# A change to a kernel

A Trainium2 kernel in Tile for eight cores. Each change is traced through the code before it is run; then its result is given, and at the end why.

## The inputs

From the reference program:

~~~python
D_MODEL = 1024
BATCH = 1
SEQ = 256
DEPTH = 1
N_MIXERS = 3
N_LAYERS_A = len(range(0, DEPTH, N_MIXERS))
N_LAYERS_B = len(range(1, DEPTH, N_MIXERS))
N_LAYERS_C = len(range(2, DEPTH, N_MIXERS))
DEEPNORM_ALPHA = (2.0 * DEPTH) ** 0.25
DEEPNORM_BETA = (8.0 * DEPTH) ** -0.25
LN_EPS = 1e-5
A_HEADS = 8
A_HEAD_DIM = D_MODEL // A_HEADS
MOBA_BLOCK = 256
MOBA_TOPK = 3
MOBA_Q_CHUNK = 16
REL_BUCKETS = 32
REL_MAX_DIST = 128
B_GROUPS = 8
B_WIDTH = 2 * D_MODEL
B_CHUNK = 128
C_HEADS = 4
C_KEY_DIM = D_MODEL // 2
C_VAL_DIM = D_MODEL
C_DK = C_KEY_DIM // C_HEADS
C_DV = C_VAL_DIM // C_HEADS
C_GATE_RANK = 16
C_GATE_NORMALIZER = 16.0
C_CHUNK = 64
C_IN_WIDTH = 2 * C_KEY_DIM + 2 * C_VAL_DIM + C_GATE_RANK
N_EXPERTS = 32
TOP_K = 4
D_EXPERT = D_MODEL
SWIGLU_LIMIT = 7.0
SWIGLU_ALPHA = 1.702
MOE_ROW_BLOCK = 128
kernel_name = "hybrid_moba_gmlp_gla_moe_deepnorm"
_drawn_inputs = setup_float32
def setup_float32(seed: int = 0) -> dict:
    key = jax.random.key(0)
    ks = jax.random.split(key, 23)
    f32 = jnp.float32
    D = D_MODEL
    def nrm(k, shape, scale):
        return jax.random.normal(k, shape, f32) * scale
    return {
        "x": nrm(ks[0], (BATCH, SEQ, D), 1.0),
        "rel_bias": nrm(ks[1], (REL_BUCKETS, A_HEADS), 0.5),
        "a_w_in": nrm(ks[2], (N_LAYERS_A, D, 3 * D), D ** -0.5),
        "a_w_out": nrm(ks[3], (N_LAYERS_A, D, D), D ** -0.5 * DEEPNORM_BETA),
        "b_w_in": nrm(ks[4], (N_LAYERS_B, D, 2 * B_WIDTH), D ** -0.5),
        "b_ln_g": 1.0 + nrm(ks[5], (N_LAYERS_B, B_WIDTH), 0.02),
        "b_ln_b": nrm(ks[6], (N_LAYERS_B, B_WIDTH), 0.02),
        "b_w_s": nrm(ks[7], (N_LAYERS_B, B_GROUPS, B_CHUNK, B_CHUNK), B_CHUNK ** -0.5),
        "b_b_s": 1.0 + nrm(ks[8], (N_LAYERS_B, B_GROUPS, B_CHUNK), 0.02),
        "b_w_out": nrm(ks[9], (N_LAYERS_B, B_WIDTH, D), B_WIDTH ** -0.5 * DEEPNORM_BETA),
        "c_w_in": nrm(ks[10], (N_LAYERS_C, D, C_IN_WIDTH), D ** -0.5),
        "c_w_gk_up": nrm(ks[11], (N_LAYERS_C, C_GATE_RANK, C_KEY_DIM), C_GATE_RANK ** -0.5),
        "c_b_gk": nrm(ks[12], (N_LAYERS_C, C_KEY_DIM), 0.1),
        "c_norm_g": 1.0 + nrm(ks[13], (N_LAYERS_C, C_DV), 0.02),
        "c_w_out": nrm(ks[14], (N_LAYERS_C, C_VAL_DIM, D), C_VAL_DIM ** -0.5 * DEEPNORM_BETA),
        "ln_g": 1.0 + nrm(ks[15], (DEPTH, 2, D), 0.02),
        "ln_b": nrm(ks[16], (DEPTH, 2, D), 0.02),
        "moe_w_router": nrm(ks[17], (DEPTH, D, N_EXPERTS), D ** -0.5),
        "moe_b_router": nrm(ks[18], (DEPTH, N_EXPERTS), 0.01),
        "moe_w_gate_up": nrm(ks[19], (DEPTH, N_EXPERTS, D, 2 * D_EXPERT), D ** -0.5),
        "moe_b_gate_up": nrm(ks[20], (DEPTH, N_EXPERTS, 2 * D_EXPERT), 0.01),
        "moe_w_down": nrm(ks[21], (DEPTH, N_EXPERTS, D_EXPERT, D), D_EXPERT ** -0.5 * DEEPNORM_BETA),
        "moe_b_down": nrm(ks[22], (DEPTH, N_EXPERTS, D), 0.01),
    }
def setup_float32(seed=0):
    import zlib
    import numpy as np
    out = dict(_drawn_inputs(seed))
    spreads = {}
    factors = {'moe_b_router': 3.173, 'moe_b_gate_up': 8.0, 'moe_b_down': 8.0}
    for name, (base, spread) in spreads.items():
        noise = np.random.default_rng([zlib.crc32(name.encode()), seed]).standard_normal(out[name].shape)
        drawn = base * np.exp(spread * noise) if base else spread * noise
        out[name] = __import__('jax').numpy.asarray(drawn.astype(out[name].dtype))
    for name, factor in factors.items():
        out[name] = (out[name] * factor).astype(out[name].dtype)
    return out
def setup_inputs():
    return {k: jnp.asarray(v).astype(jnp.bfloat16) for k, v in setup_float32(0).items()}
~~~

## The kernel

This version passes the check below.

~~~python
import math
import numpy as np
import concourse.bass as bass
import concourse.tile as tile
from concourse import mybir
F32 = mybir.dt.float32
BF = mybir.dt.bfloat16
ALU = mybir.AluOpType
ACTF = mybir.ActivationFunctionType
AX = mybir.AxisListType
ALL8 = ("core_a", "core_b", "hbm")
ALPHA = 2.0 ** 0.25
EPS = 1e-5
C = 64
NE = 4
NBUF = 13
def input_shard_spec():
    return {
        "rel_bias": (None, ALL8),
        "a_w_in": (None, "hbm", None),
        "a_w_out": (None, ALL8, None),
        "moe_w_gate_up": (None, ALL8, None, None),
        "moe_b_gate_up": (None, ALL8, None),
        "moe_w_down": (None, ALL8, None, None),
        "moe_b_down": (None, ALL8, None),
    }
def _bucket(n):
    if n < 16:
        return max(n, 0)
    v = np.float32(np.log(np.float32(n) / np.float32(16))) / np.float32(math.log(8.0)) * np.float32(16)
    return min(16 + int(v), 31)
def _onehot():
    oh = np.zeros((33, 384), np.float32)
    for u in range(383):
        n = 255 - u
        if n >= 0:
            oh[_bucket(n), u] = 1
        else:
            oh[32, u] = -1e30
    return oh
def kernel(tc, ins, outs):
    nc = tc.nc
    import ml_dtypes
    from contextlib import ExitStack
    from concourse.libnrt import PhysicalAddress, get_dma_mask_from_physical, logical_to_physical_core_id
    out = outs[0]
    ohdram = nc.inline_tensor(_onehot().astype(ml_dtypes.bfloat16), name="kohot")
    V, A, T, G, SP = nc.vector, nc.scalar, nc.tensor, nc.gpsimd, nc.sync
    es = ExitStack()
    with es:
        es.enter_context(tc.manual_schedule())
        const = es.enter_context(tc.sbuf_pool(name="const", bufs=1))
        shr = es.enter_context(tc.sbuf_pool(name="shr", bufs=1))
        small = es.enter_context(tc.sbuf_pool(name="small", bufs=1))
        wpool = es.enter_context(tc.sbuf_pool(name="wp", bufs=NBUF))
        gqs = const.tile([128, 128], F32, name="gqs")
        sel = const.tile([128, 2, 32], BF, name="sel")
        iota_t = const.tile([128, 256], BF, name="iota")
        qsel = const.tile([4, 128], BF, name="qsel")
        fold = const.tile([128, 48], F32, name="fold")
        ident_t = const.tile([128, 128], BF, name="ident")
        flip_t = const.tile([128, 128], BF, name="flip")
        upper_t = const.tile([128, 128], BF, name="upper")
        ones_t = const.tile([128, 128], BF, name="ones")
        eps2 = const.tile([128, 2], F32, name="eps2")
        mh = const.tile([128, 1], F32, name="mh")
        scr = const.tile([128, 1], F32, name="scr")
        r1 = shr.tile([128, 2, 1024], BF, name="r1")
        HX = 1088
        hx = shr.tile([128, 2, HX], BF, name="hx")
        r3 = [shr.tile([128, 2, 256], BF, name=f"r3{q}") for q in range(4)]
        og = shr.tile([128, 8, 256], BF, name="og")
        rqk = shr.tile([128, 2, 256], BF, name="rqk")
        rv = shr.tile([128, 2, 128], BF, name="rv")
        cc = es.enter_context(tc.collective(
            replica_groups=[list(range(8))],
            shared_outs=[r1[:], hx[:], og[:], rqk[:], rv[:]] + [r[:] for r in r3], sems=9))
        s1, s2, s4, s5, s6 = cc.sems[:5]
        s3 = cc.sems[5:]
        pa = ExitStack()
        att = pa.enter_context(tc.sbuf_pool(name="att", bufs=1))
        rb = small.tile([33, 1], BF, name="rb")
        oh = att.tile([33, 384], BF, name="oh")
        wout = att.tile([128, 1024], BF, name="wout")
        wr = small.tile([128, 4, 2, 32], BF, name="wr")
        V.memset(ones_t[:], 1.0)
        V.memset(rb[32:33, :], 1.0)
        SP.dma_start(out=wout[:], in_=ins["a_w_out"][0])
        A.dma_start(out=rb[0:32, :], in_=ins["rel_bias"][:, :])
        A.dma_start(out=oh[:], in_=ohdram[:, :])
        G.affine_select(ident_t[:], ones_t[:], pattern=[[1, 128]], compare_op=ALU.is_equal, fill=0.0, base=0,
                        channel_multiplier=-1)
        G.affine_select(flip_t[:], ones_t[:], pattern=[[1, 128]], compare_op=ALU.is_equal, fill=0.0, base=-127,
                        channel_multiplier=1)
        G.affine_select(upper_t[:], ones_t[:], pattern=[[1, 128]], compare_op=ALU.is_gt, fill=0.0, base=0,
                        channel_multiplier=-1)
        ident = ident_t[:]
        V.memset(eps2[:, 0:1], 0.0)
        V.memset(eps2[:, 1:2], EPS)
        V.memset(mh[:], -0.5)
        bd = small.tile([8, 4, 2, 256], BF, name="bd")
        V.memset(bd[:], 0.0)
        V.tensor_reduce(fold[:, 0:32], ident.rearrange("p (a b) -> p b a", b=32), AX.X, ALU.add)
        V.tensor_scalar(gqs[:].rearrange("p (a b) -> p a b", b=32),
                        fold[:, 0:32].unsqueeze(1).to_broadcast([128, 4, 32]), 1.0 / 1024, None, ALU.mult)
        V.tensor_reduce(fold[:, 32:48], ident.rearrange("p (a b) -> p b a", b=16), AX.X, ALU.add)
        V.memset(sel[:], 0.0)
        for j in range(2):
            V.tensor_copy(sel[:, j, j::2], fold[:, 32:48])
        V.tensor_copy(qsel[:].rearrange("q (a b) -> q a b", b=32),
                      ident[0:4, 0:4].unsqueeze(2).to_broadcast([4, 4, 32]))
        A.dma_start(out=wr[:], in_=ins["moe_w_router"][0].rearrange("(q p h) e -> p q h e", q=4, h=2))
        pid = nc.partition_id()
        own, oth = bass.ds(pid % 2, 1), bass.ds(1 - pid % 2, 1)
        x_sb = att.tile([128, 2, 512], BF, name="x_sb")
        xv = ins["x"][0].rearrange("(j p) c -> p j c", p=128)
        SP.dma_start(out=x_sb[:], in_=xv[:, :, bass.ds(pid % 2 * 512, 512)])
        wqkv = att.tile([128, 4, 3, 256], BF, name="wqkv")
        win = ins["a_w_in"][0].rearrange("(k p) f -> p k f", p=128)
        for i in range(3):
            SP.dma_start(out=wqkv[:, :, i, :], in_=win[:, :, bass.ds(pid // 2 * 256 + i * 1024, 256)])
        xo = small.tile([128, 256], BF, name="xo")
        for q in range(4):
            G.dma_start(out=xo[32 * q:32 * q + 32, :],
                        in_=ins["x"][0][bass.ds(pid * 32, 32), q * 256:(q + 1) * 256])
        lnq = att.tile([4, 4, 256], BF, name="lnq")
        br = small.tile([1, 32], BF, name="br")
        bgr = small.tile([64, 128], BF, name="bgr")
        toep = att.tile([128, 256], BF, name="toep")
        tape = att.tile([1, 384], BF, name="tape")
        engs = [mybir.EngineType.PE, mybir.EngineType.DVE, mybir.EngineType.Activation, mybir.EngineType.Pool]
        def peers(arm):
            chip0 = arm.logical - arm.logical % 8
            return [logical_to_physical_core_id(chip0 + r, arm.node_id_4, trn_type="TRN2") for r in range(8)]
        wgu, wdn = {}, {}
        flight = []
        def paced(dst, src):
            d = SP.dma_start(out=dst, in_=src)
            if len(flight) >= 4:
                tc.add_manual_dep(
                    d.ins, flight[-4].ins.name,
                    mybir.DependencyInfo(mybir.DependencyClass.Sync, mybir.DependencyReason.DATA),
                    reason="bounded number of weight loads in flight")
            flight.append(d)
        def load_gu(e):
            src = ins["moe_w_gate_up"][0][e].rearrange("(k p) f -> p k f", p=128)
            for hf in range(2):
                for h in range(2):
                    t = wpool.tile([128, 8, 512], BF, name="wt")
                    f0 = h * 1024 + hf * 512
                    for k in range(0, 8, 2):
                        paced(t[:, k:k + 2, :], src[:, k:k + 2, f0:f0 + 512])
                    wgu[e, hf, h] = t
        def load_dn(e):
            src = ins["moe_w_down"][0][e].rearrange("(k p) f -> p k f", p=128)
            for hf in range(2):
                t = wpool.tile([128, 8, 512], BF, name="wt")
                if (e, hf) != (NE - 1, 1):
                    for k in range(0, 8, 2):
                        paced(t[:, k:k + 2, :], src[:, k:k + 2, hf * 512:hf * 512 + 512])
                    for a in range(2):
                        wdn[e, 2 * hf + a] = t[:, :, a * 256:a * 256 + 256]
                else:
                    for a in range(2):
                        c0 = hf * 512 + a * 256
                        for k0, k1 in ((0, 4), (4, 8)) if a == 0 else ((0, 4), (4, 6), (6, 8)):
                            paced(t[:, k0:k1, a * 256:a * 256 + 256], src[:, k0:k1, c0:c0 + 256])
                        wdn[e, 2 * hf + a] = t[:, :, a * 256:a * 256 + 256]
        def load_all():
            load_gu(0)
            for e in range(1, NE):
                load_gu(e)
                load_dn(e - 1)
            load_dn(NE - 1)
        load_all()
        lngb = small.tile([128, 4, 256], F32, name="lngb")
        bgu = small.tile([128, NE, 2, 8], F32, name="bgu")
        h1 = small.tile([128, 256], F32, name="h1")
        z = small.tile([128, 256], F32, name="z")
        zz = small.tile([128, 256], F32, name="zz")
        def residual(n, src):
            w = small.tile([128, 256], F32, name="rw" + n)
            r = small.tile([128, 2, 256], BF, name="rr" + n)
            V.tensor_scalar(w[:], src, ALPHA, None, ALU.mult)
            V.tensor_copy(r[:, 0, :], w[:])
            V.tensor_tensor(r[:, 1, :], w[:], r[:, 0, :], ALU.subtract)
            return r
        def layer_norm(ps, n, gi, psum, tag, dst):
            st = small.tile([128, 2], F32, name="st" + n)
            A.activation(z[:], ps, ACTF.Square, accum_out=st[:, 1:2])
            V.tensor_reduce(st[:, 0:1], ps, AX.X, ALU.add)
            pst = psum.tile([128, 2], F32, name="pst" + n, tag=tag)
            T.matmul(pst[:], gqs[:], st[:], start=True, stop=True)
            mt = small.tile([128, 4], F32, name="mt" + n)
            V.tensor_tensor(mt[:, 0:2], pst[:], eps2[:], ALU.add)
            V.scalar_tensor_tensor(mt[:, 2:3], mt[:, 0:1], mt[:, 0:1], mt[:, 1:2], ALU.mult, ALU.subtract,
                                   reverse1=True)
            G.tensor_tensor(mt[:, 3:4], mt[:, 2:3], mh[:], ALU.pow)
            V.scalar_tensor_tensor(zz[:], ps, mt[:, 0:1], lngb[:, gi, :], ALU.subtract, ALU.mult)
            V.scalar_tensor_tensor(dst, zz[:], mt[:, 3:4], lngb[:, 2 + gi, :], ALU.mult, ALU.add)
        with tc.psum_pool(name="psA", bufs=1) as psA:
            A.activation(scr[:], mh[:], ACTF.Exp)
            wm = psA.tile([128, 128], F32, name="wm", tag="b0")
            def warm(n):
                for _ in range(n):
                    T.matmul(wm[:], ones_t[:], ones_t[:], start=True, stop=True)
            warm(26)
            tp_ps = psA.tile([1, 384], F32, name="tp_ps", tag="b7")
            T.matmul(tp_ps[:], rb[:], oh[:], start=True, stop=True)
            V.tensor_copy(tape[:], tp_ps[:])
            tsrc = tape[:]
            A.dma_start(out=toep[:], in_=bass.AP(tsrc.tensor, tsrc.offset, [list(tsrc.ap[0]), [1, 128], [1, 256]]))
            warm(10)
            xT = att.tile([128, 4, 2, 128], BF, name="xT")
            for j in range(2):
                ps = psA.tile([128, 4, 128], BF, name="xt_ps", tag=f"b{1 + j}")
                for k in range(4):
                    T.transpose(ps[:, k, :], x_sb[:, j, k * 128:(k + 1) * 128], ident)
                (V.tensor_copy if j == 0 else A.copy)(xT[:, :, j, :], ps[:])
            warm(10)
            xTf = xT[:].rearrange("p k j t -> p k (j t)")
            qT_ps = psA.tile([128, 2, 256], F32, name="qT_ps", tag="b3")
            kT_ps = psA.tile([128, 2, 256], F32, name="kT_ps", tag="b4")
            v_ps = psA.tile([128, 2, 2, 128], F32, name="v_ps", tag="b5")
            for i, ps in enumerate((qT_ps, kT_ps)):
                for hd in range(2):
                    for k in range(4):
                        T.matmul(ps[:, hd, :], wqkv[:, k, i, hd * 128:hd * 128 + 128], xTf[:, k, :],
                                 start=k == 0, stop=k == 3)
            for j in range(2):
                for k in range(4):
                    T.matmul(v_ps[:, j].rearrange("p h d -> p (h d)"), xT[:, k, j, :], wqkv[:, k, 2, :],
                             start=k == 0, stop=k == 3)
            scale = 128.0 ** -0.5
            sqk = att.tile([128, 2, 256], BF, name="sqk")
            sv = att.tile([128, 2, 128], BF, name="sv")
            V.tensor_scalar(sqk[:, 0:1, :], qT_ps[:, oth, :], scale, None, ALU.mult)
            A.copy(sqk[:, 1:2, :], kT_ps[:, oth, :])
            A.copy(sv[:].unsqueeze(2), v_ps[:, :, oth, :])
            for arm in tc.SwitchCoreId([mybir.EngineType.Pool]):
                phys = peers(arm)
                rank = arm.logical % 8
                dst = PhysicalAddress.from_phys(phys[rank ^ 1], node_id=arm.node_id_4)
                mask = get_dma_mask_from_physical(phys[rank], phys[rank ^ 1])
                cc.remote_dma(rqk[:], sqk[:], remote_sem=s5, pid=dst.pnc, routing_id=dst.rid, dma_engine_mask=mask)
                cc.remote_dma(rv[:], sv[:], remote_sem=s6, pid=dst.pnc, routing_id=dst.rid, dma_engine_mask=mask)
            inc = bin(mask).count("1")
            G.dma_start(out=lnq[:, 0:2, :], in_=ins["ln_g"][0].rearrange("l (q c) -> q l c", q=4))
            G.dma_start(out=lnq[:, 2:4, :], in_=ins["ln_b"][0].rearrange("l (q c) -> q l c", q=4))
            G.dma_start(out=bgr[:], in_=ins["moe_b_gate_up"][0].rearrange("e (m f) -> (e m) f", f=128))
            G.dma_start(out=br[:], in_=ins["moe_b_router"][:, :])
            for j in range(2):
                G.dma_start(out=bd[4 * j:4 * j + 4, :, j, :],
                            in_=ins["moe_b_down"][0].rearrange("e (q c) -> e q c", q=4))
            warm(24)
            qT = att.tile([128, 256], BF, name="qT")
            kT = att.tile([128, 256], BF, name="kT")
            v = att.tile([128, 2, 128], BF, name="v")
            cc.wait_inc(s5, inc, acquire=[rqk[:]])
            V.scalar_tensor_tensor(qT[:].unsqueeze(1), qT_ps[:, own, :], scale, rqk[:, 0:1, :], ALU.mult, ALU.add)
            V.tensor_tensor(kT[:].unsqueeze(1), kT_ps[:, own, :], rqk[:, 1:2, :], ALU.add)
            s_pss = []
            for j in range(2):
                n = 128 * (j + 1)
                s_ps = psA.tile([128, n], F32, name="s_ps", tag=f"b{6 + j}")
                T.matmul(s_ps[:], qT[:, j * 128:(j + 1) * 128], kT[:, 0:n], start=True, stop=False)
                T.matmul(s_ps[:], flip_t[:], toep[:, 256 - n:256], start=False, stop=True)
                s_pss.append(s_ps)
            warm(12)
            p_sb = [att.tile([128, 128 * (j + 1)], BF, name=f"p{j}") for j in range(2)]
            nm = [small.tile([128, 1], F32, name=f"nm{j}") for j in range(2)]
            sm = [small.tile([128, 1], F32, name=f"sm{j}") for j in range(2)]
            for j in range(2):
                V.tensor_reduce(nm[j][:], s_pss[j][:], AX.X, ALU.max, negate=True)
                A.activation(p_sb[j][:], s_pss[j][:], ACTF.Exp, bias=nm[j][:], scale=1.0, accum_out=sm[j][:])
            cc.wait_inc(s6, inc, acquire=[rv[:]])
            for j in range(2):
                V.reciprocal(sm[j][:], sm[j][:])
                V.tensor_scalar(p_sb[j][:], p_sb[j][:], sm[j][:], None, ALU.mult)
            V.tensor_tensor(v[:].unsqueeze(2), v_ps[:, :, own, :], rv[:].unsqueeze(2), ALU.add)
            pT_ps = psA.tile([128, 3, 128], BF, name="pT_ps", tag="b0")
            T.transpose(pT_ps[:, 0, :], p_sb[0][:], ident)
            T.transpose(pT_ps[:, 1, :], p_sb[1][:, 0:128], ident)
            T.transpose(pT_ps[:, 2, :], p_sb[1][:, 128:256], ident)
            pT = att.tile([128, 3, 128], BF, name="pT")
            V.tensor_copy(pT[:], pT_ps[:])
            o_ps = psA.tile([128, 256], F32, name="o_ps", tag="b3")
            T.matmul(o_ps[:, 0:128], v[:, 0, :], pT[:, 0, :], start=True, stop=True)
            T.matmul(o_ps[:, 128:256], v[:, 0, :], pT[:, 1, :], start=True, stop=False)
            T.matmul(o_ps[:, 128:256], v[:, 1, :], pT[:, 2, :], start=False, stop=True)
            oT = att.tile([128, 256], BF, name="oT")
            V.tensor_copy(oT[:], o_ps[:])
            tpart = att.tile([128, 2, 1024], BF, name="tpart")
            oTv = oT[:].rearrange("d (p j) -> d j p", j=2)
            for j in range(2):
                for h in range(2):
                    ps = psA.tile([128, 512], F32, name="t_ps", tag=f"b{[1, 2, 4, 5][2 * j + h]}")
                    T.matmul(ps[:], oTv[:, j, :], wout[:, h * 512:(h + 1) * 512], start=True, stop=True)
                    (V.tensor_copy if h == 0 else A.copy)(tpart[:, j, h * 512:(h + 1) * 512], ps[:])
            G.iota(iota_t[:], pattern=[[1, 256]], base=1, channel_multiplier=0, allow_small_or_imprecise_dtypes=True)
            V.memset(og[:], 0.0)
            i1 = cc.remote_dma_broadcast_einops(r1[:], tpart[:], remote_sem=s1,
                                                rearrange="R (S p) j c -> S (R p) j c")
            for hf in range(2):
                ps = psA.tile([128, 512], F32, name="ln_ps", tag=f"b{6 + hf}")
                T.matmul(ps[:], qsel[:], lnq[:, 2 * hf:2 * hf + 2, :].rearrange("q a c -> q (a c)"),
                         start=True, stop=True)
                V.tensor_copy(lngb[:, 2 * hf:2 * hf + 2, :].rearrange("q a c -> q (a c)"), ps[:])
            ps = psA.tile([128, NE, 2, 8], BF, name="bg_ps", tag="b3")
            T.transpose(ps[:].rearrange("p e h m -> p (e h m)"), bgr[:], ident[0:64, 0:64])
            V.tensor_copy(bgu[:], ps[:])
            V.tensor_scalar(bgu[:, :, 1, :], bgu[:, :, 1, :], 1.0, None, ALU.add)
            rx = residual("1", xo[:])
            z_ps = psA.tile([128, 256], F32, name="z_ps", tag="b6")
            for s in range(2):
                T.matmul(z_ps[:], ident, rx[:, s, :], start=s == 0, stop=False)
            cc.wait_inc(s1, i1, acquire=[r1[:]])
            for q in range(4):
                for j in range(2):
                    T.matmul(z_ps[32 * q:32 * q + 32, :], sel[:, j, :], r1[:, j, q * 256:(q + 1) * 256],
                             start=False, stop=j == 1)
            layer_norm(z_ps[:], "1", 0, psA, "b7", h1[:])
            hl = att.tile([128, 2, 256], BF, name="hl")
            V.tensor_copy(hl[:, 0, :], h1[:])
            V.tensor_tensor(hl[:, 1, :], h1[:], hl[:, 0, :], ALU.subtract)
            hT_ps = psA.tile([128, 2, 2, 128], BF, name="hT_ps", tag="b3")
            for s in range(2):
                for hh in range(2):
                    T.transpose(hT_ps[:, s, hh, :], hl[:, s, hh::2], ident)
            hT = att.tile([128, 2, 2, 128], BF, name="hT")
            V.tensor_copy(hT[:], hT_ps[:])
            hs = att.tile([32, HX], BF, name="hs")
            for hf in range(2):
                ps = psA.tile([32, 2, 256], F32, name="hs_ps", tag=f"b{1 + hf}")
                for q in range(2):
                    qq = hf * 2 + q
                    T.matmul(ps[:, q, :], ident[:, 32 * qq:32 * qq + 32], hl[:, 0, :], start=True, stop=True)
                A.copy(hs[:, hf * 512:(hf + 1) * 512], ps[:].rearrange("p a c -> p (a c)"))
            lg_ps = psA.tile([32, 32], F32, name="lg_ps", tag="b4")
            T.matmul(lg_ps[:], ones_t[0:1, 0:32], br[:], start=True, stop=False)
            for s in range(2):
                for q in range(4):
                    for hh in range(2):
                        T.matmul(lg_ps[:], hT[:, s, hh, 32 * q:32 * q + 32], wr[:, q, hh, :],
                                 start=False, stop=s + q + hh == 5)
            lg = small.tile([32, 32], F32, name="lg")
            V.tensor_copy(lg[:], lg_ps[:])
            m8 = small.tile([32, 8], F32, name="m8")
            V.max(m8[:], lg[:])
            nm = small.tile([32, 1], F32, name="rnm")
            V.tensor_scalar(nm[:], m8[:, 0:1], -1.0, None, ALU.mult)
            ex = small.tile([32, 32], F32, name="ex")
            A.activation(ex[:], lg[:], ACTF.Exp, bias=nm[:], scale=1.0)
            gt = small.tile([32, 32], F32, name="gt")
            sm = small.tile([32, 1], F32, name="rsm")
            V.scalar_tensor_tensor(gt[:], lg[:], m8[:, 3:4], ex[:], ALU.is_ge, ALU.mult, accum_out=sm[:])
            V.reciprocal(sm[:], sm[:])
            V.tensor_scalar(gt[:], gt[:], sm[:], None, ALU.mult)
            V.tensor_copy(hs[:, 1024:1056], gt[:])
            V.tensor_tensor(hs[:, 1056:1088], gt[:], hs[:, 1024:1056], ALU.subtract)
            i2 = cc.remote_dma_broadcast_einops(hx[:], hs[:], remote_sem=s2,
                                                repeat="R (p j) c -> S (R p) j c", sizes={"p": 16, "j": 2})
            A.activation(scr[0:32, :], mh[0:32, :], ACTF.Sigmoid)
            rh = residual("2", h1[:])
            cc.wait_inc(s2, i2, acquire=[hx[:]])
        pa.close()
        with tc.sbuf_pool(name="moe", bufs=1) as moe, tc.psum_pool(name="psB", bufs=1) as psB:
            gl = moe.tile([128, 2, 4], F32, name="gl")
            g4 = bass.ds(pid * 4 + 1024, 4)
            V.tensor_tensor(gl[:], hx[:, :, bass.ds(pid * 4 + 1024, 4)], hx[:, :, bass.ds(pid * 4 + 1056, 4)], ALU.add)
            mk = moe.tile([128, 2, 4], BF, name="mk")
            V.tensor_scalar(mk[:], gl[:], 0.0, None, ALU.is_gt)
            glb = moe.tile([128, 2, 4], BF, name="glb")
            V.tensor_copy(glb[:], gl[:])
            pc_ps = psB.tile([128, 4, 4], F32, name="pc_ps", tag="y0")
            pos_ps = pc_ps[:, 0:2, :]
            cnt_ps = pc_ps[0:1, 2:4, :]
            T.matmul(pos_ps.rearrange("p j e -> p (j e)"), upper_t[:], mk[:].rearrange("p j e -> p (j e)"),
                     start=True, stop=False)
            T.matmul(pos_ps[:, 1, :], ones_t[:], mk[:, 0, :], start=False, stop=True)
            T.matmul(cnt_ps.rearrange("p j e -> p (j e)"), ones_t[:, 0:1], mk[:].rearrange("p j e -> p (j e)"),
                     start=True, stop=True)
            gtt_ps = psB.tile([8, 128], BF, name="gtt_ps", tag="y1")
            T.transpose(gtt_ps[:], glb[:].rearrange("p j e -> p (j e)"), ident)
            gT = moe.tile([8, 128], BF, name="gT")
            A.copy(gT[:], gtt_ps[:])
            f_ps = {}
            for q in range(4):
                f_ps[q] = psB.tile([128, 2, 256], F32, name="f_ps", tag=f"f{q}")
                T.matmul(f_ps[q][:].rearrange("p j c -> p (j c)"), gT[:],
                         bd[:, q, :, :].rearrange("e j c -> e (j c)"), start=True, stop=False)
            posm = moe.tile([128, 2, 4], F32, name="posm")
            V.scalar_tensor_tensor(posm[:], pos_ps, 1.0, mk[:], ALU.add, ALU.mult)
            S = moe.tile([128, 2, 4, C], BF, name="S")
            SG = moe.tile([128, 2, 4, C], BF, name="SG")
            iob = iota_t[:, 0:C].unsqueeze(1).to_broadcast([128, 8, C])
            Sv = S[:].rearrange("p j e s -> p (j e) s")
            SGv = SG[:].rearrange("p j e s -> p (j e) s")
            V.tensor_tensor(Sv, iob, posm[:].rearrange("p j e -> p (j e)").unsqueeze(2).to_broadcast([128, 8, C]),
                            ALU.is_equal)
            G.tensor_tensor(SGv, Sv, gl[:].rearrange("p j e -> p (j e)").unsqueeze(2).to_broadcast([128, 8, C]),
                            ALU.mult)
            cnt = moe.tile([1, 8], F32, name="cnt")
            V.tensor_copy(cnt[:, 4:8], cnt_ps[:, 0, :])
            V.tensor_tensor(cnt[:, 0:4], cnt_ps[:, 1, :], cnt[:, 4:8], ALU.add)
            V.tensor_reduce(cnt[:, 4:5], cnt[:, 0:4], AX.X, ALU.max)
            cnti = moe.tile([1, 5], mybir.dt.int32, name="cnti")
            V.tensor_copy(cnti[:], cnt[:, 0:5])
            xg = moe.tile([128, 8, NE, C], BF, name="xg")
            for kk in range(4):
                ps = psB.tile([128, 2, NE * C], F32, name="xg_ps", tag=["hg", "hu", "y0", "y1"][kk])
                for a in range(2):
                    k = kk * 2 + a
                    for j in range(2):
                        T.matmul(ps[:, a, :], hx[:, j, k * 128:(k + 1) * 128],
                                 S[:, j, :, :].rearrange("p e s -> p (e s)"), start=j == 0, stop=j == 1)
                (V.tensor_copy if kk % 2 == 0 else A.copy)(
                    xg[:, 2 * kk:2 * kk + 2, :, :].rearrange("p a e s -> p a (e s)"), ps[:])
            aTs = {}
            def act(e, hf, ps):
                ms = slice(4 * hf, 4 * hf + 4)
                g = moe.tile([128, 4, C], F32, name="g", bufs=2)
                u = moe.tile([128, 4, C], F32, name="u", bufs=2)
                sg = moe.tile([128, 4, C], F32, name="sg", bufs=2)
                V.tensor_tensor(g[:], ps[:, 0], bgu[:, e, 0, ms].unsqueeze(2).to_broadcast([128, 4, C]), ALU.add)
                V.tensor_tensor(u[:], ps[:, 1], bgu[:, e, 1, ms].unsqueeze(2).to_broadcast([128, 4, C]), ALU.add)
                V.tensor_scalar(g[:], g[:], 7.0, None, ALU.min)
                A.activation(sg[:], g[:], ACTF.Sigmoid, scale=1.702)
                V.tensor_scalar(u[:], u[:], 8.0, -6.0, ALU.min, ALU.max)
                V.tensor_tensor(u[:], u[:], g[:], ALU.mult)
                V.tensor_tensor(aTs[e][:, ms, :], u[:], sg[:], ALU.mult)
            def gate_up(e, only=None):
                if only in (None, 0):
                    aTs[e] = moe.tile([128, 8, C], BF, name="aT", bufs=3)
                for hf in range(2) if only is None else [only]:
                    ps = psB.tile([128, 2, 4, C], F32, name="hps", tag=["hg", "hu"][hf])
                    for h in range(2):
                        for m in range(4):
                            for k in range(8):
                                T.matmul(ps[:, h, m, :], wgu[e, hf, h][:, k, m * 128:(m + 1) * 128],
                                         xg[:, k, e, :], start=k == 0, stop=k == 7)
                    act(e, hf, ps)
            def down(e, yps, r0, q, ks=8):
                for k in range(ks):
                    T.matmul(yps[q // 2][r0:r0 + C, (q % 2) * 256:(q % 2) * 256 + 256], aTs[e][:, k, :],
                             wdn[e, q][:, k, :], start=k == 0, stop=k == ks - 1)
            def evac(yps, q):
                ysb = moe.tile([128, 256], BF, name="ysb", bufs=4)
                A.copy(ysb[:], yps[q // 2][:, (q % 2) * 256:(q % 2) * 256 + 256])
                return ysb
            def combine(q, ysb, pr, stop=False):
                for j in range(2):
                    T.matmul(f_ps[q][:, j, :], GT[:, pr, j, :], ysb[:], start=False, stop=stop and j == 1)
            gate_up(0)
            gt_ps = psB.tile([128, 2, 2, 128], BF, name="gt_ps", tag="y0")
            for pr in range(2):
                for j in range(2):
                    T.transpose(gt_ps[:, pr, j, :], SG[:, j, 2 * pr:2 * pr + 2, :].rearrange("p e s -> p (e s)"),
                                ident)
            GT = moe.tile([128, 2, 2, 128], BF, name="GT")
            A.copy(GT[:].rearrange("p a j t -> p (a j t)"), gt_ps[:].rearrange("p a j t -> p (a j t)"))
            gate_up(1)
            yps = [psB.tile([128, 512], F32, name="yps", tag=f"y{h}") for h in range(2)]
            for q in range(4):
                down(0, yps, 0, q)
            most = nc.values_load(cnti[0:1, 4:5], engines=engs, min_val=0, max_val=256)
            with tc.If(most > C, preferred_fallthrough_block=False, label="ovf"):
                cnts = [nc.values_load(cnti[0:1, e:e + 1], engines=engs, min_val=0, max_val=256) for e in range(NE)]
                with tc.sbuf_pool(name="ovf", bufs=1) as ov:
                    for e in range(NE):
                        with tc.If(cnts[e] > C):
                            overflow(nc, ov, psB, ins, e, dict(
                                posm=posm, gl=gl, iota=iota_t[:], ident=ident, hx=hx, bgu=bgu, f_ps=f_ps))
            gate_up(2)
            for q in range(4):
                down(1, yps, C, q)
            ys = [evac(yps, q) for q in range(4)]
            gate_up(3, 0)
            for q in range(4):
                combine(q, ys[q], 0)
            gate_up(3, 1)
            yps = [psB.tile([128, 512], F32, name="yps", tag=f"y{h}") for h in range(2)]
            down(2, yps, 0, 0)
            down(2, yps, 0, 1)
            KD = 2
            at_ps = psB.tile([128, KD, 128], BF, name="at_ps", tag="hg")
            for i in range(KD):
                T.transpose(at_ps[C:128, i, :], aTs[3][:, 8 - KD + i, :], ident)
            at = moe.tile([128, KD, 128], BF, name="at")
            A.copy(at[C:128], at_ps[C:128])
            down(2, yps, 0, 2)
            ag_ps = psB.tile([128, KD, 256], F32, name="ag_ps", tag="hu")
            for i in range(KD):
                T.matmul(ag_ps[:, i, :], at[C:128, i, :], GT[C:128, 1].rearrange("p j t -> p (j t)"),
                         start=True, stop=True)
            ag = moe.tile([128, KD, 256], BF, name="ag")
            V.tensor_copy(ag[:], ag_ps[:])
            down(2, yps, 0, 3)
            z2_ps = psB.tile([128, 256], F32, name="z2_ps", tag="hg")
            for s in range(2):
                T.matmul(z2_ps[:], ident, rh[:, s, :], start=s == 0, stop=False)
            incs = []
            def send(q):
                fq = moe.tile([128, 2, 256], BF, name=f"fq{q}")
                V.tensor_copy(fq[:, 0, :], f_ps[q][:, 0, :])
                A.copy(fq[:, 1, :], f_ps[q][:, 1, :])
                incs.append(cc.remote_dma_broadcast_einops(
                    r3[q][:], fq[:], remote_sem=s3[q], rearrange="R (S p) j c -> S (R p) j c"))
            down(3, yps, C, 0)
            y0 = evac(yps, 0)
            down(3, yps, C, 1)
            y1 = evac(yps, 1)
            combine(0, y0, 1, stop=True)
            send(0)
            down(3, yps, C, 2)
            y2 = evac(yps, 2)
            combine(1, y1, 1, stop=True)
            send(1)
            down(3, yps, C, 3, ks=8 - KD)
            y3 = evac(yps, 3)
            combine(2, y2, 1, stop=True)
            send(2)
            combine(3, y3, 1)
            for i in range(KD):
                for j in range(2):
                    T.matmul(f_ps[3][:, j, :], ag[:, i, j * 128:j * 128 + 128], wdn[3, 3][:, 8 - KD + i, :],
                             start=False, stop=i == KD - 1 and j == 1)
            send(3)
            for q in range(4):
                cc.wait_inc(s3[q], incs[q], acquire=[r3[q][:]])
                for j in range(2):
                    T.matmul(z2_ps[32 * q:32 * q + 32, :], sel[:, j, :], r3[q][:, j, :], start=False,
                             stop=j == 1)
            ob = moe.tile([128, 256], BF, name="ob")
            layer_norm(z2_ps[:], "2", 1, psB, "y1", ob[:])
            for arm in tc.SwitchCoreId([mybir.EngineType.Pool]):
                phys = peers(arm)
                dst = PhysicalAddress.from_phys(phys[0], node_id=arm.node_id_4)
                masks = [get_dma_mask_from_physical(p, phys[0]) for p in phys]
                rank = arm.logical % 8
                cc.remote_dma(og[:, rank, :], ob[:], remote_sem=s4, pid=dst.pnc, routing_id=dst.rid,
                              dma_engine_mask=masks[rank])
                if rank == 0:
                    cc.wait_inc(s4, sum(bin(m).count("1") for m in masks), acquire=[og[:]])
            ov = out[0].rearrange("(r i) (q c) -> q i r c", i=32, q=4)
            for q in range(4):
                [SP, A][q % 2].dma_start(out=ov[q], in_=og[32 * q:32 * q + 32, :, :])
def overflow(nc, ov, psB, ins, e, t):
    V, A, T, G = nc.vector, nc.scalar, nc.tensor, nc.gpsimd
    N = 256 - C
    posm, gl, ident, hx, bgu, f_ps = (t[k] for k in ("posm", "gl", "ident", "hx", "bgu", "f_ps"))
    chunks = [(0, 128), (128, N - 128)]
    S = ov.tile([128, 2, N], BF, name="oS")
    SG = ov.tile([128, 2, N], BF, name="oSG")
    for j in range(2):
        V.tensor_scalar(S[:, j, :], t["iota"][:, C:256], posm[:, j, e:e + 1], None, ALU.is_equal)
        V.tensor_scalar(SG[:, j, :], S[:, j, :], gl[:, j, e:e + 1], None, ALU.mult)
    GT = ov.tile([128, 2, 2, 128], BF, name="oGT")
    gps = psB.tile([128, 2, 2, 128], BF, name="ogps", tag="hg")
    for ci, (c0, n) in enumerate(chunks):
        for j in range(2):
            T.transpose(gps[0:n, ci, j, :], SG[:, j, c0:c0 + n], ident)
        V.tensor_copy(GT[0:n, ci], gps[0:n, ci])
    xg = ov.tile([128, 8, N], BF, name="oxg")
    for k in range(8):
        ps = psB.tile([128, N], F32, name="oxps", tag=["hg", "hu"][k % 2])
        for j in range(2):
            T.matmul(ps[:], hx[:, j, k * 128:(k + 1) * 128], S[:, j, :], start=j == 0, stop=j == 1)
        V.tensor_copy(xg[:, k, :], ps[:])
    aT = ov.tile([128, 8, N], BF, name="oaT")
    wsrc = ins["moe_w_gate_up"][0][e].rearrange("(k p) f -> p k f", p=128)
    for i in range(4):
        w = ov.tile([128, 2, 8, 256], BF, name="owt")
        for h in range(2):
            G.dma_start(out=w[:, h], in_=wsrc[:, :, h * 1024 + i * 256:h * 1024 + i * 256 + 256])
        for m in range(2):
            mm = 2 * i + m
            pss = [psB.tile([128, N], F32, name="ohps", tag=tg) for tg in ("hg", "hu")]
            for h in range(2):
                for k in range(8):
                    T.matmul(pss[h][:], w[:, h, k, m * 128:(m + 1) * 128], xg[:, k, :], start=k == 0, stop=k == 7)
            g = ov.tile([128, N], F32, name="og_")
            u = ov.tile([128, N], F32, name="ou_")
            sg = ov.tile([128, N], F32, name="osg")
            V.tensor_scalar(g[:], pss[0][:], bgu[:, e, 0, mm:mm + 1], 7.0, ALU.add, ALU.min)
            V.tensor_scalar(u[:], pss[1][:], bgu[:, e, 1, mm:mm + 1], 8.0, ALU.add, ALU.min)
            V.tensor_scalar(u[:], u[:], -6.0, None, ALU.max)
            A.activation(sg[:], g[:], ACTF.Sigmoid, scale=1.702)
            V.tensor_tensor(u[:], u[:], g[:], ALU.mult)
            V.tensor_tensor(aT[:, mm, :], u[:], sg[:], ALU.mult)
    dsrc = ins["moe_w_down"][0][e].rearrange("(k p) f -> p k f", p=128)
    for q in range(4):
        w = ov.tile([128, 2, 8, 256], BF, name="owt")
        G.dma_start(out=w[:, 0], in_=dsrc[:, :, q * 256:q * 256 + 256])
        ys = ov.tile([128, 2, 256], BF, name="oys")
        for ci, (c0, n) in enumerate(chunks):
            yps = psB.tile([128, 256], F32, name="oyps", tag=["hg", "hu"][ci])
            for k in range(8):
                T.matmul(yps[0:n, :], aT[:, k, c0:c0 + n], w[:, 0, k, :], start=k == 0, stop=k == 7)
            V.tensor_copy(ys[0:n, ci, :], yps[0:n, :])
        for j in range(2):
            for ci, (c0, n) in enumerate(chunks):
                T.matmul(f_ps[q][:, j, :], GT[0:n, ci, j, :], ys[0:n, ci, :], start=False, stop=False)
~~~

## The check

Each version is built for the chip and then run in the instruction-level simulator with its race detector on. The run must end, and the outputs must be finite and agree with the reference within bounds. A version can fail by a data race, a semaphore race, a deadlock, NaN or inf, wrong values, a read of memory that it has not written, or a refusal by the build. The simulator fills memory that was never written with NaN and refuses most reads of bytes that still belong to an earlier tile. Tile gives a tile its slot at its first write; tiles of one tag take their slots in the order in which the code first writes them, while other ready work may be reordered; a deadlock over slots is found when the kernel is built.

## Change 1, to the kernel above

~~~diff
--- before.py
+++ after.py
@@ -86,6 +86,9 @@
         V.memset(ones_t[:], 1.0)
         V.memset(rb[32:33, :], 1.0)
         SP.dma_start(out=wout[:], in_=ins["a_w_out"][0])
+        w00 = wpool.tile([128, 8, 512], BF, name="wt")
+        SP.dma_start(out=w00[:, 0:2, :],
+                     in_=ins["moe_w_gate_up"][0][0].rearrange("(k p) f -> p k f", p=128)[:, 0:2, 0:512])
         A.dma_start(out=rb[0:32, :], in_=ins["rel_bias"][:, :])
         A.dma_start(out=oh[:], in_=ohdram[:, :])
         G.affine_select(ident_t[:], ones_t[:], pattern=[[1, 128]], compare_op=ALU.is_equal, fill=0.0, base=0,
@@ -146,9 +149,10 @@
             src = ins["moe_w_gate_up"][0][e].rearrange("(k p) f -> p k f", p=128)
             for hf in range(2):
                 for h in range(2):
-                    t = wpool.tile([128, 8, 512], BF, name="wt")
+                    first = (e, hf, h) == (0, 0, 0)
+                    t = w00 if first else wpool.tile([128, 8, 512], BF, name="wt")
                     f0 = h * 1024 + hf * 512
-                    for k in range(0, 8, 2):
+                    for k in range(2 if first else 0, 8, 2):
                         paced(t[:, k:k + 2, :], src[:, k:k + 2, f0:f0 + 512])
                     wgu[e, hf, h] = t
         def load_dn(e):
@@ -278,6 +282,7 @@
                 V.reciprocal(sm[j][:], sm[j][:])
                 V.tensor_scalar(p_sb[j][:], p_sb[j][:], sm[j][:], None, ALU.mult)
             V.tensor_tensor(v[:].unsqueeze(2), v_ps[:, :, own, :], rv[:].unsqueeze(2), ALU.add)
+            rx = residual("1", xo[:])
             pT_ps = psA.tile([128, 3, 128], BF, name="pT_ps", tag="b0")
             T.transpose(pT_ps[:, 0, :], p_sb[0][:], ident)
             T.transpose(pT_ps[:, 1, :], p_sb[1][:, 0:128], ident)
@@ -298,7 +303,6 @@
                     T.matmul(ps[:], oTv[:, j, :], wout[:, h * 512:(h + 1) * 512], start=True, stop=True)
                     (V.tensor_copy if h == 0 else A.copy)(tpart[:, j, h * 512:(h + 1) * 512], ps[:])
             G.iota(iota_t[:], pattern=[[1, 256]], base=1, channel_multiplier=0, allow_small_or_imprecise_dtypes=True)
-            V.memset(og[:], 0.0)
             i1 = cc.remote_dma_broadcast_einops(r1[:], tpart[:], remote_sem=s1,
                                                 rearrange="R (S p) j c -> S (R p) j c")
             for hf in range(2):
@@ -310,7 +314,6 @@
             T.transpose(ps[:].rearrange("p e h m -> p (e h m)"), bgr[:], ident[0:64, 0:64])
             V.tensor_copy(bgu[:], ps[:])
             V.tensor_scalar(bgu[:, :, 1, :], bgu[:, :, 1, :], 1.0, None, ALU.add)
-            rx = residual("1", xo[:])
             z_ps = psA.tile([128, 256], F32, name="z_ps", tag="b6")
             for s in range(2):
                 T.matmul(z_ps[:], ident, rx[:, s, :], start=s == 0, stop=False)
@@ -384,11 +387,6 @@
             T.transpose(gtt_ps[:], glb[:].rearrange("p j e -> p (j e)"), ident)
             gT = moe.tile([8, 128], BF, name="gT")
             A.copy(gT[:], gtt_ps[:])
-            f_ps = {}
-            for q in range(4):
-                f_ps[q] = psB.tile([128, 2, 256], F32, name="f_ps", tag=f"f{q}")
-                T.matmul(f_ps[q][:].rearrange("p j c -> p (j c)"), gT[:],
-                         bd[:, q, :, :].rearrange("e j c -> e (j c)"), start=True, stop=False)
             posm = moe.tile([128, 2, 4], F32, name="posm")
             V.scalar_tensor_tensor(posm[:], pos_ps, 1.0, mk[:], ALU.add, ALU.mult)
             S = moe.tile([128, 2, 4, C], BF, name="S")
@@ -406,6 +404,7 @@
             V.tensor_reduce(cnt[:, 4:5], cnt[:, 0:4], AX.X, ALU.max)
             cnti = moe.tile([1, 5], mybir.dt.int32, name="cnti")
             V.tensor_copy(cnti[:], cnt[:, 0:5])
+            G.memset(og[:], 0.0)
             xg = moe.tile([128, 8, NE, C], BF, name="xg")
             for kk in range(4):
                 ps = psB.tile([128, 2, NE * C], F32, name="xg_ps", tag=["hg", "hu", "y0", "y1"][kk])
@@ -416,6 +415,11 @@
                                  S[:, j, :, :].rearrange("p e s -> p (e s)"), start=j == 0, stop=j == 1)
                 (V.tensor_copy if kk % 2 == 0 else A.copy)(
                     xg[:, 2 * kk:2 * kk + 2, :, :].rearrange("p a e s -> p a (e s)"), ps[:])
+            f_ps = {}
+            for q in range(4):
+                f_ps[q] = psB.tile([128, 2, 256], F32, name="f_ps", tag=f"f{q}")
+                T.matmul(f_ps[q][:].rearrange("p j c -> p (j c)"), gT[:],
+                         bd[:, q, :, :].rearrange("e j c -> e (j c)"), start=True, stop=False)
             aTs = {}
             def act(e, hf, ps):
                 ms = slice(4 * hf, 4 * hf + 4)
@@ -429,7 +433,7 @@
                 V.tensor_scalar(u[:], u[:], 8.0, -6.0, ALU.min, ALU.max)
                 V.tensor_tensor(u[:], u[:], g[:], ALU.mult)
                 V.tensor_tensor(aTs[e][:, ms, :], u[:], sg[:], ALU.mult)
-            def gate_up(e, only=None):
+            def gate_up(e, only=None, fill=0):
                 if only in (None, 0):
                     aTs[e] = moe.tile([128, 8, C], BF, name="aT", bufs=3)
                 for hf in range(2) if only is None else [only]:
@@ -437,11 +441,15 @@
                     for h in range(2):
                         for m in range(4):
                             for k in range(8):
+                                if fill and h == 1 and m == 0 and k in (2, 4, 6):
+                                    keep_warm(fill)
                                 T.matmul(ps[:, h, m, :], wgu[e, hf, h][:, k, m * 128:(m + 1) * 128],
                                          xg[:, k, e, :], start=k == 0, stop=k == 7)
                     act(e, hf, ps)
-            def down(e, yps, r0, q, ks=8):
+            def down(e, yps, r0, q, ks=8, fill=0):
                 for k in range(ks):
+                    if fill and k in (2, 4, 6):
+                        keep_warm(fill)
                     T.matmul(yps[q // 2][r0:r0 + C, (q % 2) * 256:(q % 2) * 256 + 256], aTs[e][:, k, :],
                              wdn[e, q][:, k, :], start=k == 0, stop=k == ks - 1)
             def evac(yps, q):
@@ -478,17 +486,22 @@
             gate_up(3, 0)
             for q in range(4):
                 combine(q, ys[q], 0)
-            gate_up(3, 1)
+            zt = psB.tile([128, 512], F32, name="zt", tag="hg")
+            z2_ps = zt[:, 0:256]
+            def keep_warm(n):
+                for _ in range(n):
+                    T.matmul(zt[:, 256:384], ones_t[:], ones_t[:], start=True, stop=True)
+            gate_up(3, 1, fill=8)
             yps = [psB.tile([128, 512], F32, name="yps", tag=f"y{h}") for h in range(2)]
-            down(2, yps, 0, 0)
+            down(2, yps, 0, 0, fill=4)
             down(2, yps, 0, 1)
             KD = 2
-            at_ps = psB.tile([128, KD, 128], BF, name="at_ps", tag="hg")
+            at_ps = psB.tile([128, KD, 128], BF, name="at_ps", tag="hu")
             for i in range(KD):
                 T.transpose(at_ps[C:128, i, :], aTs[3][:, 8 - KD + i, :], ident)
             at = moe.tile([128, KD, 128], BF, name="at")
             A.copy(at[C:128], at_ps[C:128])
-            down(2, yps, 0, 2)
+            down(2, yps, 0, 2, fill=5)
             ag_ps = psB.tile([128, KD, 256], F32, name="ag_ps", tag="hu")
             for i in range(KD):
                 T.matmul(ag_ps[:, i, :], at[C:128, i, :], GT[C:128, 1].rearrange("p j t -> p (j t)"),
@@ -496,17 +509,13 @@
             ag = moe.tile([128, KD, 256], BF, name="ag")
             V.tensor_copy(ag[:], ag_ps[:])
             down(2, yps, 0, 3)
-            z2_ps = psB.tile([128, 256], F32, name="z2_ps", tag="hg")
-            for s in range(2):
-                T.matmul(z2_ps[:], ident, rh[:, s, :], start=s == 0, stop=False)
             incs = []
             def send(q):
                 fq = moe.tile([128, 2, 256], BF, name=f"fq{q}")
-                V.tensor_copy(fq[:, 0, :], f_ps[q][:, 0, :])
-                A.copy(fq[:, 1, :], f_ps[q][:, 1, :])
+                (A.copy if q == 3 else V.tensor_copy)(fq[:], f_ps[q][:])
                 incs.append(cc.remote_dma_broadcast_einops(
                     r3[q][:], fq[:], remote_sem=s3[q], rearrange="R (S p) j c -> S (R p) j c"))
-            down(3, yps, C, 0)
+            down(3, yps, C, 0, fill=6)
             y0 = evac(yps, 0)
             down(3, yps, C, 1)
             y1 = evac(yps, 1)
@@ -520,19 +529,21 @@
             y3 = evac(yps, 3)
             combine(2, y2, 1, stop=True)
             send(2)
-            combine(3, y3, 1)
             for i in range(KD):
                 for j in range(2):
                     T.matmul(f_ps[3][:, j, :], ag[:, i, j * 128:j * 128 + 128], wdn[3, 3][:, 8 - KD + i, :],
-                             start=False, stop=i == KD - 1 and j == 1)
+                             start=False, stop=False)
+            combine(3, y3, 1, stop=True)
             send(3)
+            for s in range(2):
+                T.matmul(z2_ps, ident, rh[:, s, :], start=s == 0, stop=False)
             for q in range(4):
                 cc.wait_inc(s3[q], incs[q], acquire=[r3[q][:]])
                 for j in range(2):
                     T.matmul(z2_ps[32 * q:32 * q + 32, :], sel[:, j, :], r3[q][:, j, :], start=False,
                              stop=j == 1)
             ob = moe.tile([128, 256], BF, name="ob")
-            layer_norm(z2_ps[:], "2", 1, psB, "y1", ob[:])
+            layer_norm(z2_ps, "2", 1, psB, "y1", ob[:])
             for arm in tc.SwitchCoreId([mybir.EngineType.Pool]):
                 phys = peers(arm)
                 dst = PhysicalAddress.from_phys(phys[0], node_id=arm.node_id_4)
~~~

### Trace

1. The hunks, in order.
 - `w00` takes the first `wt` slot (wpool, 13 slots); SP loads its rows k=0..1 early.
 - `load_gu` reuses `w00` for (0,0,0) and starts its k loop at 2.
 - `rx = residual("1", xo[:])` moves ahead of the `pT` transposes.
 - The clear of `og` leaves V before the `r1` broadcast and becomes `G.memset(og[:], 0.0)` after `cnti`.
 - The four `f_ps` bias matmuls (tags f0..f3) move after the `xg` loop.
 - `gate_up` and `down` gain `fill`; `keep_warm` writes `zt[:, 256:384]`.
 - `zt` (tag hg, one bank) carries `z2_ps = zt[:, 0:256]`; `at_ps` moves from hg to hu.
 - `send` evacuates with one engine; the order of the `f_ps[3]` additions changes; the residual matmuls into `z2_ps` move after `send(3)`; `layer_norm` receives an access pattern.

2. The early weights. Does the hoisted DMA carry the right bytes? For e=0, hf=0, h=0 the loop has f0=0 and wrote `t[:, 0:2, :]` from `src[:, 0:2, 0:512]`; the new DMA is that slice with the same rearrange. The loop `range(2, 8, 2)` gives k=2, 4, 6, so rows 2..7 follow and all 8 are written.
 Does `w00` enter the rotation correctly? It has `name="wt"`, as the others do, and is the first written. `load_gu(0)` then makes three tiles instead of four; the total remains 16+8=24. The fourteenth still waits for the first, `wgu[0,0,0]`, released by `gate_up(0)`. The early DMA joins no `flight` entry, so each later dependency still points backward by four on SP. No cycle arises.

3. The moved residual. It reads `xo`, filled by four G DMAs issued before the attention section. It writes `rw1` and `rr1`, used nowhere else. V may wait for `xo` there, but those DMAs do not depend on V. `rx` is still written before `T.matmul(z_ps[:], ident, rx[:, s, :], ...)`. This closes.

4. The bias matmuls. `gT` comes from `A.copy(gT[:], gtt_ps[:])`, before the `xg` loop, and has its own slot. Tags y0 and y1 go pc_ps, gtt_ps, then xg_ps; the readers `posm`, `cnt` and `gT` precede the replacements. The first other user of `f_ps` is `overflow`, after gate_up(1), and then `combine(q, ys[q], 0)`. Each bank still receives its `start=True` over both 256-column halves before any addition. The banks are hg, hu, y0, y1, f0..f3: eight, as before.

5. The clear of `og`: may it land after a peer's data on core 0? Every core writes `og[:, rank, :]` of core 0. In the old order the V memset preceded V writes of `hs`, which the `hx` broadcast needs.
 Now a peer's write follows its `ob`, which follows `cc.wait_inc(s3[q], incs[q], ...)` for q=0..3; those counts need core 0's `r3` broadcasts, which follow the memset in the code. Thus the remaining link is core 0's memset to core 0's four sends.
 If the sends are issued by Pool, as the Pool `SwitchCoreId` arms suggest, the memset lies ahead of them in that queue. The Trainium skill's GPSIMD page warns that consecutive Pool instructions are not a barrier between the Q7 cores, so queue order alone is not completion of the memset.
 What else lies between? The sends need `fq`, which needs `combine`, all of gate_up(0..3) and the down products; none of these reads `og`. The output DMAs are tracked accesses after the memset locally, but a peer does not wait on those. How a cross-core send orders prior Pool work is not printed. By time, the memset precedes the first send by four experts' matmuls, and the peer's write follows a further round trip. A reported race therefore stays possible, not shown.

6. Reads of `og`. On ranks 1..7, `og` is read by the output DMAs after the memset, a local dependency, so no unwritten bytes are read. On rank 0 all eight slices are acquired through s4. The operand is SBUF, legal for Pool.

7. The hg slot. Order on hg: hps of gate_up(3,0), then `zt`. `zt` is first written by `keep_warm(8)` inside gate_up(3,1), at h=1, m=0, k=2. The old tile's readers are act(3,0)'s two additions on V, issued earlier and waiting only for earlier PE work. So PE waits for V and V does not wait for this PE instruction. After `zt` no tile uses hg.

8. The hu slot. hps of (3,1), then `at_ps`, then `ag_ps`. `at_ps` transposes `aTs[3][:, 6..7, :]`, which needs act(3,1), whose additions are the readers of the old hu tile. `ag_ps` needs `at`, copied from `at_ps`. Each replacement waits on work already issued, so no cycle.

9. Zero regions. Can `keep_warm` destroy a sum? The PSUM page of the Trainium skill states that a `first_mm` clears the bits of the whole bank in the quadrants written, here all four. The fillers run before k=2, 4 and 6 of an open group, but gate_up(3,1)'s group is in hu and `down`'s in y0 or y1; `zt` is in hg. The bank's other user, `z2_ps`, starts after `send(3)`.
 The last fillers belong to `down(3, yps, C, 0, fill=6)`, three times six matmuls at k=2, 4, 6. `down(3, yps, C, 3, ks=8 - KD)` has no fill. Matmuls complete in program order, and the context is `tc.manual_schedule()`. No filler follows `T.matmul(z2_ps, ident, rh[:, 0, :], start=True)`, so this closes.

10. Values and coverage in `zt`. The s=0 matmul overwrites all 128 partitions of columns 0:256; s=1 and the `sel` products add. Columns 384:512 are never written and never read. A filler's shape is 128 by 128, fitting 256:384. `keep_warm` is bound before the first call with a nonzero `fill`; earlier calls short-circuit. `z2_ps` being a slice, `z2_ps[32*q:32*q+32, :]` and the operand of `layer_norm` address the same bytes.

11. `f_ps[3]`. The two `ag` terms (k=6, 7) now add before `combine(3, y3, 1, stop=True)`, with k=0..5 in y3. All use `start=False` on a bank started by the bias, so the sum is the same apart from rounding. The last matmul, j=1, has stop true, and `send(3)` follows. `send` copies [128, 2, 256] from one bank to a same-shape bf16 tile: one reader per bank, legal for both V and ACT.

12. Weighing. Slots, banks and accumulation order close by lines. The riskiest new access is the Pool clear of `og`; its chain closes through `cc.wait_inc(s3[q], ...)` except for Pool's own memset-to-send link, for which no printed line shows a failure. The forecast is a pass, with a data race on `og` as the leading alternative.

Verdict before the run: it passes the check (chance of passing: 72 in 100).

### Result

The version failed with a data race.

~~~text
concourse.bass_interp.WorkerRaceCondition: Worker process crashed during simulation: 1 (exit code 1)
Worker 1 raised bass_rust.RaceCondition: Multi-core race on og_126: prior op issued by core 0, current op issued by core 1 (detected on core 0)
WRITE(og_126) without proper synchronization with prior op WRITE(og_126) which is core 0 Pool instruction #23, but this WRITE is only synchronized with core 0 Pool instructions through #22.
Prior Instruction I-1663 :  PL Memset out=[dt.bfloat16@og_126_set:[[2048, 128], [1, 2048]]] mode=Const constant=0  update:S[Pool_88]++1 layer=timed_kernel
Current Instruction I-4209 :  PL RemoteDMAHostgenTriggerAnt wait:S[monotonic_255]>=R[Pool_monotonic_255_cnt] out=[dt.bfloat16@og_126_set+256:[[2048, 128], [1, 256]]] in=[dt.bfloat16@ob_4190_set:[[256, 128], [1, 256]]] local_sem_update=SyncUpdate(sync_type='semaphore', id=131, ant_name='DMAHOSTGEN1_88', update_mode='sem-add-imm', update_value=16, update_reg=None) dma_engine_masks=[65535] alu_ops=[0] n_srcs=[1] n_dsts=[1] dst_core_ids=[4] dst_routing_ids=[0] dst_write_sems=[103] dst_write_sem_names=['collective_2_88'] src_core_ids=[256] src_read_sems=[256] src_read_sem_names=['']  layer=timed_ke [cut]
Prior Instruction Traceback:
File "kernel.py", line 407, in kernel
G.memset(og[:], 0.0)
Current Instruction Traceback:
File "kernel.py", line 552, in kernel
cc.remote_dma(og[:, rank, :], ob[:], remote_sem=s4, pid=dst.pnc, routing_id=dst.rid,
~~~

## Trying a fix

Step 5 left this link open. The clear of `og` is core 0's Pool instruction #23; core 1's `cc.remote_dma(og[:, rank, :], ...)` is ordered only behind core 0's Pool instructions through #22. The Pool work just before the clear is the `SGv` product, likely #22: the `GT` transposes wait for it, `combine` reads `GT`, and `fq`, the `r3` sends and core 1's `ob` follow. Nothing on that chain waits for the clear, added by `G.memset(og[:], 0.0)`. Issue order does not supply its completion. A repair can put the clear's completion before core 0's sends. Placing it ahead of the `SGv` product makes the existing wait for that product cover it, and keeps it on Pool, out of V's queue.

~~~diff
--- before.py
+++ after.py
@@ -397,4 +397,5 @@
             V.tensor_tensor(Sv, iob, posm[:].rearrange("p j e -> p (j e)").unsqueeze(2).to_broadcast([128, 8, C]),
                             ALU.is_equal)
+            G.memset(og[:], 0.0)
             G.tensor_tensor(SGv, Sv, gl[:].rearrange("p j e -> p (j e)").unsqueeze(2).to_broadcast([128, 8, C]),
                             ALU.mult)
@@ -405,5 +406,4 @@
             cnti = moe.tile([1, 5], mybir.dt.int32, name="cnti")
             V.tensor_copy(cnti[:], cnt[:, 0:5])
-            G.memset(og[:], 0.0)
             xg = moe.tile([128, 8, NE, C], BF, name="xg")
             for kk in range(4):
~~~

The tensor engine's wait for `SG` now counts the clear as well, and every `fq` depends on that engine's later `combine`, so all peers' writes follow the clear. No tile, slot or bank changes, and the clear waits for no new producer. The remaining risk is a second fault behind this one, in the shared `zt` bank or the moved additions; steps 7 to 11 found those sound. A pass is expected. Chance of passing: 90 in 100.

The patched version passed the check.

The patched version passes, so with the clear ahead of the `SGv` product the order reaches core 1's write; it was not run on a chip. That this product was instruction #22 stays a guess at left-out numbering. The patch cures the fault. It gives up the `SGv` product's place ahead of the clear on Pool. `V.memset(og[:], 0.0)` at the late place would also do, since V later writes `fq` for the first three sends.

## Why change 1 failed

The rule comes from the message: a peer's write into `og` must be ordered after the completion of the local clear, not after its place in the Pool queue.

In the passing kernel `V.memset(og[:], 0.0)` preceded V work that later sends waited on. In the patched version the `SGv` product has that part: each Q7 core finishes its share of the clear before its share of the product, over the same 128 partitions.

On a chip no printed line shows harm.

The trace in hindsight. Step 5 reached the right pair and the right gap, "core 0's memset to core 0's four sends", and noted that Pool queue order is not completion. It then fell back on "By time, the memset precedes the first send by four experts' matmuls", and step 12 turned that into a pass with "no printed line shows a failure". The check asks whether anything orders the accesses; elapsed time orders nothing.

What was not done was to list the Pool compute instructions on either side of the memset. `G.tensor_tensor(SGv, ...)` comes before it and feeds the sends; the next, `G.tensor_tensor(mt[:, 3:4], ...)` of the second layer norm, comes after them.

Steps 7 to 11 hold; the patched version keeps their lines as they were and passes.

To carry over. When a local clear of a remotely written buffer moves to another engine or later in the code, find a wait that the peers' writes transitively follow, either for the clear itself or for a later compute instruction on that same engine, or an explicit drain of that engine after the clear that they follow; a long time gap or queue position before a send does not count.
